# A change to a kernel

A Trainium2 kernel in Tile for eight cores. Each change is traced through the code before it is run; then its result is given, and at the end why.

## The inputs

From the reference program:

~~~python
D_MODEL = 1024
BATCH = 1
SEQ = 512
DEPTH = 2
GRID_W = 64
CTX_LEN = 256
N_EVEN = (DEPTH + 1) // 2
N_ODD = DEPTH // 2
HEAD_DIM = 64
ATT_HEADS = D_MODEL // (2 * HEAD_DIM)
KV_HEADS = ATT_HEADS // 4
Q_DIM = ATT_HEADS * HEAD_DIM
KV_DIM = KV_HEADS * HEAD_DIM
ATT_COLS = Q_DIM + 2 * KV_DIM
WINDOW = 128
BLOCK = 128
SPAN = BLOCK + 2 * WINDOW
AXIS_DIM = HEAD_DIM // 2
ROPE_BASE = 10000.0
RWKV_N = 64
RWKV_HEADS = D_MODEL // (2 * RWKV_N)
RWKV_DIM = RWKV_HEADS * RWKV_N
DECAY_LORA = 64
ICLR_LORA = 64
GATE_LORA = 128
RWKV_COLS = 3 * RWKV_DIM + DECAY_LORA + ICLR_LORA + GATE_LORA
RWKV_SPLITS = [RWKV_DIM, 2 * RWKV_DIM, 3 * RWKV_DIM,
               3 * RWKV_DIM + DECAY_LORA, 3 * RWKV_DIM + DECAY_LORA + ICLR_LORA]
IN_COLS = ATT_COLS + RWKV_COLS
FOURIER_GROUPS = 4
D_FF = 4 * D_MODEL
N_MOD = 6
NORM_EPS = 1e-6
GN_EPS = 64e-5
NEG_INF = -1e30
kernel_name = "hybrid_swa_rwkv7_fnet_dit"
~~~

The reference program's inputs, by name, type and shape, before any split over the cores:

~~~text
x: bfloat16 [1, 512, 1024]
c: bfloat16 [1, 1024]
ctx: bfloat16 [1, 256, 1024]
c_ctx: bfloat16 [1024]
ada_w: bfloat16 [2, 1024, 6144]
ada_b: bfloat16 [2, 6144]
norm1_g: bfloat16 [2, 1024]
norm2_g: bfloat16 [2, 1024]
mix_w_in: bfloat16 [1, 1024, 2560]
mix_w_out: bfloat16 [1, 1024, 1024]
attn_sink: bfloat16 [1, 8]
shift_mu_prev: bfloat16 [1, 1792]
shift_mu_next: bfloat16 [1, 1792]
decay_w0: bfloat16 [1, 2, 512]
decay_w2: bfloat16 [1, 2, 64, 512]
iclr_a0: bfloat16 [1, 2, 512]
iclr_a2: bfloat16 [1, 2, 64, 512]
gate_g2: bfloat16 [1, 128, 512]
key_kk: bfloat16 [1, 512]
key_ka: bfloat16 [1, 512]
bonus_rk: bfloat16 [1, 8, 64]
lnx_g: bfloat16 [1, 512]
lnx_b: bfloat16 [1, 512]
fourier_w_out: bfloat16 [1, 1024, 1024]
mlp_w1: bfloat16 [2, 1024, 4096]
mlp_w2: bfloat16 [2, 4096, 1024]
final_g: bfloat16 [1024]
~~~

## The kernel

This version passes the check below. Parts that the changes do not touch are left out, as marked.

~~~python
import math
from contextlib import ExitStack
import numpy as np
import ml_dtypes
import concourse.bass as bass
import concourse.tile as tile
from concourse import mybir
from concourse.kernels.custom_comms.mesh import (
    tile_mesh_allgather_device,
    tile_mesh_alltoall_device,
)
BF = mybir.dt.bfloat16
F32 = mybir.dt.float32
ALU = mybir.AluOpType
AF = mybir.ActivationFunctionType
AX = mybir.AxisListType
ALL = ("core_a", "core_b", "hbm")
G8 = [list(range(8))]
NEG = -1.0e30
def input_shard_spec():
    return {
        "c": (None, ALL),
        "c_ctx": (ALL,),
        "ada_w": (None, ALL, None),
        "attn_sink": (None, ALL),
        "decay_w0": (None, None, ALL),
        "decay_w2": (None, None, None, ALL),
        "iclr_a0": (None, None, ALL),
        "iclr_a2": (None, None, None, ALL),
        "gate_g2": (None, None, ALL),
        "key_kk": (None, ALL),
        "key_ka": (None, ALL),
        "bonus_rk": (None, ALL, None),
        "lnx_g": (None, ALL),
        "lnx_b": (None, ALL),
        "fourier_w_out": (None, None, ALL),
        "mlp_w1": (None, None, ALL),
        "mlp_w2": (None, ALL, None),
    }
def _consts():
    i = np.arange(128)
    eye = np.eye(128)
    same = (i[:, None] // 64) == (i[None, :] // 64)
    cols = {}
    cols["ident"] = eye
    sel = np.zeros((128, 34))
    for h in range(2):
        base = h * 17
        pick = [0, 1, 2, 7, 8, 9, 3 + h, 5 + h, 10 + h, 12 + h, 18, 19, 20, 21, 22, 14 + h, 16 + h]
        for j, r in enumerate(pick):
            sel[r, base + j] = 1.0
    cols["sel"] = sel
    cols["ones"] = np.ones((128, 128))
    cols["_a"] = np.zeros((128, 0))
    fold = lambda m: m[:, 0:64] + m[:, 64:128]
    cols["negi4"] = np.tile(fold(-eye), (1, 4))
    cols["blk1"] = same * 1.0
    rot = np.zeros((128, 128))
    for m in range(128):
        if m % 32 < 16:
            rot[m + 16, m] = -1.0
        else:
            rot[m - 16, m] = 1.0
    cols["rot"] = rot
    sh = np.zeros((128, 64))
    sh[64 + np.arange(64), np.arange(64)] = 1.0
    cols["shift"] = sh
    mi = i % 64
    lev = []
    for b in range(6):
# ... lines 71 to 73 left out
        fwd = blk & (t2[:, None] == 1) & (t2[None, :] == 0)
        lev.append(np.concatenate([fold(-(fwd * 1.0) - eye), fold(-(fwd.T * 1.0) - eye)], axis=1))
    cols["lev"] = np.concatenate(lev, axis=1)
    s, t = i[:, None], i[None, :]
    gm = []
    for d in range(2):
        strict = same & ((s < t) if d == 0 else (s > t))
        incl = same & ((s <= t) if d == 0 else (s >= t))
        gm.append(np.concatenate([fold(strict * 1.0), fold(incl * 1.0)], axis=1))
    cols["gm"] = np.concatenate(gm, axis=1)
    cols["mge"] = np.where(s >= t, 0.0, NEG)
    cols["mle"] = np.where(s <= t, 0.0, NEG)
    off, parts, o = {}, [], 0
    for k, v in cols.items():
        off[k] = (o, o + v.shape[1])
        o += v.shape[1]
        parts.append(v)
    cb = np.concatenate(parts, axis=1).astype(ml_dtypes.bfloat16)
    half = (i >= 64).astype(np.float64)
    al = -math.exp(-0.5)
    f = np.zeros((128, 8))
    f[:, 0] = np.where(half == 0, al, -al)
    f[:, 1] = -f[:, 0]
    f[:, 2] = al
    f[:, 4] = 1e-6
    f[:, 5] = 1e-12
    f[:, 6] = 64e-5
    f[:, 7] = 0.0
    tt = np.arange(512)
    inv = 10000.0 ** (-np.arange(0, 32, 2, dtype=np.float64) / 32)
    ang = np.zeros((128, 512))
    for m in range(128):
        pos = (tt // 64) if (m % 64) < 32 else (tt % 64)
        ang[m] = pos * inv[m % 16]
    cf = np.concatenate([f, np.cos(ang), np.sin(ang)], axis=1).astype(np.float32)
    a512 = 2 * np.pi * ((tt[:, None] * tt[None, :]) % 512) / 512
    hh, rr, jj = np.meshgrid(np.arange(2), np.arange(8), np.arange(32), indexing="ij")
    perm = (64 * rr + 32 * hh + jj).reshape(-1)
    ct = (np.stack([np.cos(a512), -np.sin(a512)]) / math.sqrt(512))[:, perm][:, :, perm]
    c2 = np.arange(256)
    a256 = 2 * np.pi * ((c2[:, None] * c2[None, :]) % 256) / 256
    cc = np.stack([np.cos(a256), np.sin(a256)]) / 16.0
    return cb, off, cf, ct.astype(ml_dtypes.bfloat16), cc.astype(ml_dtypes.bfloat16)
def bc(ap, n):
    return ap.unsqueeze(len(ap.shape)).to_broadcast([*ap.shape, n])
def bcm(ap, n):
    a = ap.unsqueeze(1)
    return a.to_broadcast([ap.shape[0], n, *ap.shape[1:]])
def kernel(tc: tile.TileContext, ins: dict, outs: list) -> None:
    nc = tc.nc
    pid = nc.partition_id()
    cb_np, off, cf_np, ct_np, cc_np = _consts()
    cb_d = nc.inline_tensor(cb_np, name="cb_c")
    cf_d = nc.inline_tensor(cf_np, name="cf_c")
    ct_d = nc.inline_tensor(ct_np, name="ct_c")
    cc_d = nc.inline_tensor(cc_np, name="cc_c")
    with (
        tc.psum_pool(name="psp", bufs=8) as psp,
        nc.allow_low_precision(reason="bf16 operands"),
        nc.allow_non_contiguous_dma(reason="column loads"),
        ExitStack() as top,
    ):
        _body(tc, nc, ins, outs, pid, off, cb_d, cf_d, ct_d, cc_d, psp, top)
def _body(tc, nc, ins, outs, pid, off, cb_d, cf_d, ct_d, cc_d, psp, top):
    v, s, g, pe = nc.vector, nc.scalar, nc.gpsimd, nc.tensor
    def pool(st, name):
        return st.enter_context(tc.sbuf_pool(name=name, bufs=1, reuse_waits="tile"))
    poolP = pool(top, "P")
    stM, stZ = ExitStack(), ExitStack()
# ... lines 143 to 145 left out
    def T(name, shape, dt=F32, tag=None, bufs=None):
        if tag:
            return cur[0].tile(shape, dt, name=name, tag=tag, bufs=bufs)
        return cur[0].tile(shape, dt, name=name)
    def TP(name, shape, dt=F32):
        return poolP.tile(shape, dt, name=name)
    def TM(name, shape, dt=F32, tag=None, bufs=None):
        if tag:
            return poolM.tile(shape, dt, name=name, tag=tag, bufs=bufs)
        return poolM.tile(shape, dt, name=name)
    def poolZ_tile(name, shape, dt=F32):
        return poolZ.tile(shape, dt, name=name)
    def F7(name):
        return poolM.tile([128, 768], F32, name=name, tag="f7", bufs=5)
    def PS(shape, dt=F32):
        return psp.tile(shape, dt, name="ps", tag="ps", bufs=5)
    def PA(shape, dt=F32):
        return psp.tile(shape, dt, name="pa", tag="pa", bufs=3)
    def mm(out, lhsT, rhs, start=True, stop=True):
        return pe.matmul(out, lhsT, rhs, start=start, stop=stop, skip_group_check=True)
    sy = nc.sync
    streams = iter(range(100))
    cT = poolZ_tile("cT", [128, 2], BF)
    xin = poolZ_tile("xin", [128, 6, 1024], BF)
    W = poolZ_tile("W", [128, 8, 384], BF)
    WA = TM("WA", [128, 8, 128], BF)
    WG = TM("WG", [128, 8, 128], BF)
# ... lines 173 to 176 left out
    sy.dma_start(out=aw[0][:], in_=ins["ada_w"][0][:, 0:2048])
    sy.dma_start(out=cT[:, 0:1], in_=ins["c"][0].unsqueeze(1))
    sy.dma_start(out=cT[:, 1:2], in_=ins["c_ctx"][:].unsqueeze(1))
    for P in range(6):
        if P == 2:
            CB = T("CB", list(cb_d.shape), BF)
            na = off["_a"][1]
            sy.dma_start(out=CB[:, 0:na], in_=cb_d[:, 0:na])
        src = ins["ctx"][0, P * 128 : (P + 1) * 128, :] if P < 2 else ins["x"][0, (P - 2) * 128 : (P - 1) * 128, :]
        sy.dma_start(out=xin[:, P], in_=src)
    def cst(name):
        a, b = off[name]
        return CB[:, a:b]
    ident, ones, blk1 = cst("ident"), cst("ones"), cst("blk1")
    wsrc = ins["mix_w_in"][0].rearrange("(k p) c -> p k c", p=128)
    grow = poolZ_tile("grow", [16, 128], BF)
# ... lines 193 to 196 left out
    mp, mn = ins["shift_mu_prev"][0], ins["shift_mu_next"][0]
    r_ = 0
    for src in (mp, mn):
        sy.dma_start(out=rows[r_ : r_ + 3, :], in_=src[0:1536].rearrange("(s h) -> s h", s=3)[:, bass.ds(pid * 64, 64)])
        sy.dma_start(out=rows[r_ + 3 : r_ + 7, :], in_=src[1536:1792].rearrange("(s h) -> s h", s=4))
        r_ += 7
    sy.dma_start(out=W[:, :, 128:256], in_=wsrc[:, :, 2304:2432])
    sy.dma_start(out=rows[14:16, :], in_=ins["decay_w0"][0])
# ... lines 205 to 215 left out
    CF = T("CF", list(cf_d.shape), F32)
    sy.dma_start(out=CF[:, 0:8], in_=cf_d[:, 0:8])
    fA, fN, fS, _, _, eps12, epsg = (CF[:, j : j + 1] for j in range(7))
    COS, SIN = CF[:, 8:520], CF[:, 520:1032]
    NV = 17
    wo = T("wo", [128, 8, 1024], BF)
    fw = T("fw", [128, 8, 128], BF)
    CC = T("CC", [128, 2, 2, 256], BF)
    w1, w2 = [None, None], [None, None]
    def load_mlp(l):
        w1[l] = T(f"w1_{l}", [128, 8, 512], BF)
        w2[l] = T(f"w2_{l}", [128, 4, 1024], BF)
        s1 = ins["mlp_w1"][l].rearrange("(k p) f -> p k f", p=128)
        s2_ = ins["mlp_w2"][l].rearrange("(f p) d -> p f d", p=128)
        for h in range(2):
            sy.dma_start(out=w1[l][:, 4 * h : 4 * h + 4], in_=s1[:, 4 * h : 4 * h + 4])
        for h in range(2):
            sy.dma_start(out=w2[l][:, 2 * h : 2 * h + 2], in_=s2_[:, 2 * h : 2 * h + 2])
    warm = TP("warm", [128, 1])
    v.memset(warm[:], 1.0)
# ... lines 236 to 251 left out
    m0g = poolZ_tile("m0g", [128, 8, 32])
    tile_mesh_allgather_device(tc, m0g[:], m0s[:], "R p f -> S p R f", replica_groups=G8, stream=next(streams))
    pv = PA([128, 112], BF)
    pe.transpose(pv[:, 0:16], grow[:], ident[0:16, 0:16])
    pe.transpose(pv[:, 16:112], abrow[:], ident[0:96, 0:96])
    gv = T("gv", [128, 40])
    ab = T("ab", [128, 96])
    msq = poolZ_tile("msq", [128, 8])
    ri = poolZ_tile("ri", [128, 6])
    def sumsq(P, c0_, c1_, j, act):
        if act:
            s.activation(sq[:, c0_:c1_], xin[:, P, c0_:c1_], AF.Square, scale=1.0 / 32, accum_out=msq[:, j : j + 1])
        else:
            v.tensor_tensor_reduce(sq2[:, c0_:c1_], xin[:, P, c0_:c1_], xin[:, P, c0_:c1_], 1.0 / 1024, 0.0, ALU.mult, ALU.add, msq[:, j : j + 1])
    pts = [(PS if k < 5 else PA)([128, 6, 128], BF) for k in range(8)]
    for pp in range(3):
        P0, P1 = 2 * pp, 2 * pp + 1
        sumsq(P0, 0, 1024, P0, pp == 2)
        if pp < 2:
            sumsq(P1, 0, 1024, P1, True)
        else:
            sumsq(P1, 0, 640, P1, True)
            sumsq(P1, 640, 1024, 6, False)
            v.tensor_tensor(msq[:, 5:6], msq[:, 5:6], msq[:, 6:7], op=ALU.add)
        s.activation(ri[:, P0 : P1 + 1], msq[:, P0 : P1 + 1], AF.Sqrt, bias=epsn)
        v.reciprocal(ri[:, P0 : P1 + 1], ri[:, P0 : P1 + 1])
        for P in (P0, P1):
            v.tensor_scalar(xin[:, P], xin[:, P], ri[:, P : P + 1], None, op0=ALU.mult)
            for k in range(8):
                pe.transpose(pts[k][:, P, :], xin[:, P, k * 128 : (k + 1) * 128], ident)
    s.copy(gv[:, 0:16], pv[:, 0:16])
    s.copy(ab[:], pv[:, 16:112])
# ... lines 284 to 291 left out
    xo = TM("xo", [64, 1024], BF)
# ... lines 293 to 306 left out
        src = ins["mix_w_out"][0][512 * h : 512 * h + 512, :].rearrange("(r j) n -> j r n", j=64)
# ... lines 308 to 324 left out
    if True:
# ... lines 326 to 330 left out
        GT = TM("GT", [128, 12, 128], BF)
        g.memset(GT[:], 0.0)
        QA = TM("QA", [128, 512], BF)
        KA = TM("KA", [128, 769], BF)
# ... lines 335 to 338 left out
        RT = TM("RT", [128, 2, 4, 128], BF)
        g.memset(RT[:], 0.0)
        SS = TM("SS", [128, 12, 64], BF)
# ... lines 342 to 359 left out
    def zmm(c, lo, hi):
        ps = PS([128, hi - lo])
        for k in range(8):
            mm(ps[:], (WA[:, k] if c == 0 else WG[:, k] if c == 640 else W[:, k, c - 128 : c]), hT[:, k, lo:hi], start=k == 0, stop=k == 7)
        return ps
    CTX = ((0, 256), (256, 768))
# ... lines 366 to 372 left out
        hp = slice(0, 64) if i == 3 else slice(64, 128)
# ... lines 374 to 377 left out
    def raw(c, lo, hi, o):
        ps = zmm(c, lo, hi)
        s.copy(o[:, lo:hi], ps[:])
    def shift_pe(zb, lo, hi, i):
        n = hi - lo
        ps = PS([128, n])
        mm(ps[:], dg[:, i], zb[:, lo:hi], stop=False)
        mm(ps[:, 1:n], dg[:, i + 1], zb[:, lo : hi - 1], start=False, stop=False)
        mm(ps[:, 0 : n - 1], dg[:, i + 2], zb[:, lo + 1 : hi], start=False, stop=True)
        return ps
# ... lines 388 to 391 left out
    ps = [zmm(256, lo, hi) for lo, hi in CTX]
# ... lines 393 to 395 left out
        ps = shift_pe(zlb, lo, hi, 0)
# ... lines 397 to 399 left out
    ps = zmm(128, 0, 256)
# ... lines 401 to 403 left out
        ps = PA([128, hi - lo])
# ... lines 405 to 408 left out
        ps = (PS if lo else PA)([128, hi - lo])
# ... lines 410 to 413 left out
        ps = zmm(128, 256, 768)
# ... lines 415 to 417 left out
    D = TM("D", [128, 12, 66])
# ... lines 419 to 428 left out
    eR = poolM.tile([128, 512], F32, name="eR", tag="f7", bufs=5)
# ... lines 430 to 432 left out
    for ps, lo, hi in pss_:
        s.activation(sa[:, lo:hi], ps[:], AF.Tanh, bias=vch[:, 0:1], scale=0.5)
    s.activation(c64(eI[:]), D[:, :, 1:65], AF.Exp, scale=fN)
    KR = TM("KR", [128, 6, 256], BF)
# ... lines 437 to 441 left out
    ps = PA([128, 6])
# ... lines 443 to 449 left out
    def uid(P, d):
        return d * 6 + P
    EP = [slice(0, 64), slice(64, 128)]
    gmc = cst("gm").rearrange("p (d a n) -> p d a n", d=2, a=2)
    MN = TM("MN", [128, 2, 6, 64], BF)
    MR = TM("MR", [128, 2, 4, 64], BF)
# ... lines 456 to 461 left out
    def gram(out, lhs, roff, d, p0, mask, PX, u0):
        n = 6 - p0
        ps = PX([128, n, 64])
        for P in range(p0, 6):
            for e in range(2):
                o_ = roff + 64 * e
                mm(ps[EP[e], P - p0], lhs[EP[d], P * 128 + 64 * e : P * 128 + 64 * e + 64], KR[EP[d], P, o_ : o_ + 64])
        v.tensor_tensor(out[:, u0 : u0 + n], ps[:], mask, op=ALU.mult)
# ... lines 470 to 488 left out
    def shift_v():
        for lo, hi in CTX:
            s.copy(zvb[:, lo:hi], shift_pe(zVb, lo, hi, 9)[:])
    def shift_r():
        ps = shift_pe(zRb, 256, 768, 6)
        v.tensor_tensor(KR[:, 2:6, 128:256], p2(ps[:]), p2(eR[:]), op=ALU.mult)
        v.scalar_tensor_tensor(rk[hi_], ps[hi_], vc[hi_, 12:13], k2[hi_, 256:768], op0=ALU.mult, op1=ALU.mult)
    def shift_g():
        s.activation(sgt[:], shift_pe(zGb, 256, 768, 12)[:], AF.Tanh, scale=0.5)
    def after(i, f):
        with tc.issue_after(i.ins):
            f()
# ... lines 501 to 511 left out
    GD = [(0, 0, 0, 0), (0, 0, 1, 1), (1, 1, 1, 1)]
# ... lines 513 to 563 left out
    def rotary():
        pr = PA([128, 512])
        mm(pr[:], cst("rot"), zA[:, 256:768])
        t1 = poolM.tile([128, 512], F32, name="t1", tag="f7", bufs=5)
        t2 = poolM.tile([128, 512], F32, name="t2", tag="f7", bufs=5)
        g.tensor_tensor(t1[:], zA[:, 256:768], COS, op=ALU.mult)
        v.tensor_tensor(t2[:], pr[:], SIN, op=ALU.mult)
        v.tensor_tensor(qk[:], t1[:], t2[:], op=ALU.add)
    def keys():
        ps = PA([64, 256])
        mm(ps[:], cst("shift"), zA[:, 0:256])
        s.copy(KA[lo_, 0:256], ps[:])
        ps = PA([64, 512])
        mm(ps[:], cst("shift"), qk[:])
        s.copy(KA[lo_, 256:768], ps[:])
# ... lines 579 to 581 left out
        ps = PA([128, 384])
# ... lines 583 to 589 left out
        ps = PA([128, 256])
        mm(ps[:], q, KA[lo_, 0:256])
        v.tensor_reduce(mx[:, b, 1:2], ps[:], axis=AX.X, op=ALU.max)
    def max_rows():
        mxx = T("mxx", [128, 4])
        v.tensor_tensor(mxx[:], mx[:, :, 0], mx[:, :, 1], op=ALU.max)
        v.tensor_scalar(ngm[:], mxx[:], sk8[:], -1.0, op0=ALU.max, op1=ALU.mult)
        pr = PA([128, 512])
        for b in range(4):
            mm(pr[64:65, b * 128 : (b + 1) * 128], ngm[:, b : b + 1], ident)
        s.copy(QA[64:65, :], pr[64:65, :])
# ... lines 601 to 617 left out
        ps = PA([1, 512])
        mm(ps[:], KA[0:97, 768:769], QA[0:97, :])
        s.activation(psk[0:1, :], ps[:], AF.Exp, scale=0.125)
    def weighted():
        po = PA([128, 4, 65])
        for b in range(4):
            qs = slice(b * 128, (b + 1) * 128)
            for j in range(2):
                mm(po[:, b], pcx[:, j, qs], Vt[:, j, 0, :], start=j == 0, stop=False)
            mm(po[:, b, 64:65], psk[0:1, qs], ones[0:1, 0:1], start=False, stop=False)
            kbs = [kb for kb in (b - 1, b, b + 1) if 0 <= kb < 4]
            for kb in kbs:
                o_ = (b - max(kb - 1, 0)) * 128
                mm(po[:, b], pl[:, kb, o_ : o_ + 128], Vt[:, 2 + kb, 0, :], start=False, stop=kb == kbs[-1])
        return po
# ... lines 633 to 638 left out
    Gr = T("Gr", [128, 8, 2, 64], BF)
    def transposed(src, each):
        for h in range(3):
            ps = PA([128, 2, 128], BF)
            for q in range(2):
                pe.transpose(ps[:, q, :], src(2 * h + q), ident)
            each(h, ps)
    def rh_evac(h, ps):
        dst = RHu[:].rearrange("p (d a) n -> p d a n", d=2)[:, :, 2 * h : 2 * h + 2, 0:64]
        s.copy(dst, ps[:].rearrange("p q (d n) -> p d q n", d=2))
    def bn_evac(h, ps):
        for q in range(2):
            s.activation(Bn[:, 2 * h + q], ps[:, q], AF.Identity, scale=nn2[:, 2 * h + q : 2 * h + q + 1])
    m1s = [TP("m1sa", [128, 32]), TP("m1sb", [128, 48])]
    m1g = [TP("m1ga", [128, 8, 32]), TP("m1gb", [128, 8, 48])]
    def m1_part(i):
        m1 = PA([128, 16])
        for j in range(16):
            mm(m1[:, j : j + 1], aw[i + 1][:, j * 128 : (j + 1) * 128], sil[:, 0:1])
        o = m1s[0][:, 16 * i : 16 * i + 16] if i < 2 else m1s[1][:, 16 * i - 32 : 16 * i - 16]
        s.copy(o, m1[:])
    def m1_gather(i):
        tile_mesh_allgather_device(tc, m1g[i][:], m1s[i][:], "R p f -> S p R f", replica_groups=G8, stream=next(streams))
    def readout_grams():
        for d in range(2):
            gram(Gr[:, :, 0], Bc, 128, d, 2, MR[:, d], PA, 4 * d)
        for d in range(2):
            gram(Gr[:, :, 1], Kd, 128, d, 2, bcm(gmc[:, d, 1], 4), PA, 4 * d)
# ... lines 667 to 674 left out
        py = PA([128, 4, 64])
# ... lines 676 to 716 left out
    transposed(lambda P: Bc[:, P * 128 : (P + 1) * 128], bn_evac)
    transposed(lambda P: Kd[:, P * 128 : (P + 1) * 128], lambda h, ps: s.copy(Kt[:, 2 * h : 2 * h + 2], ps[:]))
    unit = [(P, d) for d in range(2) for P in range(6)]
    for gi in range(3):
        ps = PA([128, 4, 64])
        for j in range(4):
            u = 4 * gi + j
            for ep in EP:
                mm(ps[ep, j], Ak[ep, u], Vt[ep, unit[u][0], 1, 0:64])
        s.copy(RHu[:, 4 * gi : 4 * gi + 4, 64:128], ps[:])
    l_ = level_t(4)
    max_rows()
# ... lines 729 to 733 left out
    WU = T("WU", [128, 12, 128], BF)
    for gi in range(3):
        ps = PS([128, 4, 128])
        for j in range(4):
            for ep in EP:
                mm(ps[ep, j], Ttc[gi][ep, j], RHu[ep, 4 * gi + j])
        (v.tensor_copy if gi == 1 else s.copy)(WU[:, 4 * gi : 4 * gi + 4], ps[:])
    Hs = poolM.tile([128, 12, 64], F32, name="Hs", tag="f7", bufs=5)
    slotR = [1, 0, 5, 4, 3, 2]
    for e in range(2):
        ep = slice(64 * e, 64 * e + 64)
        i64 = ident[ep, ep]
        for d in range(2):
            dp = slice(64 * d, 64 * d + 64)
            par = e if d == 0 else 1 - e
            pg = PS([128, 6, 64])
            ph = PS([128, 6, 64])
            for P in range(6):
                j, u = (P if d == 0 else slotR[P]), uid(P, d)
                mm(pg[dp, j], WU[ep, u, 0:64], Bn[ep, P, dp], stop=False)
                mm(pg[dp, j], i64, i64, start=False, stop=True)
                mm(ph[dp, j], Bn[ep, P, dp], WU[ep, u, 64:128], stop=False)
                mm(ph[dp, j], Kt[ep, P, dp], Vt[ep, P, 1, 0:64], start=False, stop=True)
            s.copy(GT[dp].rearrange("p (a b) n -> p a b n", b=2)[:, :, par, 64 * d : 64 * d + 64], pg[dp])
            edv = ed[dp].rearrange("p (a b) -> p a b", b=2)[:, :, par]
            v.tensor_tensor(Hs[dp].rearrange("p (a b) n -> p a b n", b=2)[:, :, par, :], ph[dp], bc(edv, 64), op=ALU.mult)
    v.tensor_copy(SS[:, 1], Hs[:, 0])
    for i in range(1, 11):
        ps = PS([128, 64])
        mm(ps[:], GT[:, i], SS[:, i])
        v.scalar_tensor_tensor(SS[:, i + 1], ps[:], ed[:, i : i + 1], Hs[:, i], op0=ALU.mult, op1=ALU.add)
    py = readout_first()
    pb2 = PA([128, 512])
# ... lines 767 to 771 left out
    Gs = T("Gs", [128, 512])
    s.activation(Gs[hi_], pg2[hi_], AF.Identity, scale=vc[hi_, 13:14])
    Bs = T("Bs", [128, 512])
    v.scalar_tensor_tensor(Bs[hi_], bo[hi_], vc[hi_, 14:15], pg2[hi_], op0=ALU.add, op1=ALU.mult)
    scores()
    pv = PA([128, 24], BF)
    pe.transpose(pv[:], grow2[:], ident[0:24, 0:24])
    v.tensor_copy(gv[:, 16:40], pv[:])
    md = TP("md", [128, 80])
    def md_part(i):
        a_, n_ = (0, 32) if i == 0 else (32, 48)
        v.tensor_reduce(md[:, a_ : a_ + n_], m1g[i][:].rearrange("p r f -> p f r"), axis=AX.X, op=ALU.add)
        v.tensor_tensor(md[:, a_ : a_ + n_], md[:, a_ : a_ + n_], ab[:, 16 + a_ : 16 + a_ + n_], op=ALU.add)
    def sc_part(nm, a, gq):
        t_ = TP(nm, [128, 8])
        v.scalar_tensor_tensor(t_[:], md[:, a : a + 8], 1.0, gv[:, gq : gq + 8], op0=ALU.add, op1=ALU.mult)
        return t_[:]
    gt1 = [md[:, 0:8], md[:, 48:56]]
    sh2 = [md[:, 8:16], md[:, 56:64]]
    gt2 = [md[:, 24:32], md[:, 72:80]]
    sh11 = md[:, 32:40]
    def mult8(nm, a_, b_):
        o = TP(nm, [128, 8])
        v.tensor_tensor(o[:], a_, b_, op=ALU.mult)
        return o[:]
    one = TP("one", [1, 1])
    v.memset(one[:], 1.0)
    gfin = gv[:, 32:40]
    shb = TP("shb", [128, 3, 8], BF)
    md_part(0)
    s20 = sc_part("s20", 16, 16)
    gs = [mult8("gs0", gt1[0], s20)]
    v.tensor_copy(shb[:, 0], sh2[0])
    def shift_bias(l):
        ps = PA([128, 4])
        for f in range(4):
            for k in range(8):
                mm(ps[:, f : f + 1], w1[l][:, k, f * 128 : (f + 1) * 128], shb[:, l, k : k + 1], start=k == 0, stop=k == 7)
        o = TP(f"sb{l}", [128, 4])
        v.tensor_copy(o[:], ps[:])
        return o
    for P in range(2, 6):
        for e in range(2):
            j = 2 * (P - 2) + e
            es = slice(64 * e, 64 * e + 64)
            mm(py[es, P - 2], RT[:, 0, P - 2, es], SS[:, 4 + j], start=False, stop=False)
            last_py = mm(py[es, P - 2], RT[:, 1, P - 2, es], SS[:, 11 - j], start=False, stop=True)
    cat = T("cat", [128, 512], BF)
    with tc.issue_after(last_py.ins):
        po = weighted()
    bst = T("bst", [128, 4, 6])
    mv = T("mv", [128, 4, 2])
    for P in range(4):
        v.bn_stats(bst[:, P], py[:, P])
    s.activation(warm[:], bst[:, 0, 0:1], AF.Sqrt, scale=0.0, bias=epsn)
    for P in range(4):
        v.bn_aggr(mv[:, P], bst[:, P])
    sd = T("sd", [128, 4])
    s.activation(sd[:], mv[:, :, 1], AF.Sqrt, bias=epsg)
    v.reciprocal(sd[:], sd[:])
    nmd = T("nmd", [128, 4])
    v.scalar_tensor_tensor(nmd[:], mv[:, :, 0], -1.0, sd[:], op0=ALU.mult, op1=ALU.mult)
    yts = [T("yta", [128, 2, 64], BF), T("ytb", [128, 2, 64], BF)]
    for P in range(4):
        if P % 2:
            s.activation(yts[1][:, P // 2], py[:, P], AF.Identity, scale=sd[:, P : P + 1], bias=nmd[:, P : P + 1])
        else:
            last_yt = v.tensor_scalar(yts[0][:, P // 2], py[:, P], mv[:, P, 0:1], sd[:, P : P + 1], op0=ALU.subtract, op1=ALU.mult)
    pty = PS([128, 512], BF)
    for P in range(4):
        last_gn = pe.transpose(pty[hi_, P * 128 : (P + 1) * 128], yts[P % 2][:, P // 2], ident)
    with tc.issue_after(last_yt.ins):
        rz = T("rz", [128, 4])
        v.reciprocal(rz[:], po[:, :, 64])
        ao = T("ao", [128, 4, 64], BF)
        v.tensor_tensor(ao[:], po[:, :, 0:64], bc(rz[:], 64), op=ALU.mult)
        pto = PA([64, 512], BF)
        for b in range(4):
            pe.transpose(pto[:, b * 128 : (b + 1) * 128], ao[:, b], ident)
        s.copy(cat[lo_], pto[:])
    yg = T("yg", [128, 512])
    v.tensor_tensor(yg[hi_], pty[hi_], Gs[hi_], op=ALU.mult)
    v.tensor_tensor(cat[hi_], yg[hi_], Bs[hi_], op=ALU.add)
    rec = TP("rec", [128, 8, 64], BF)
    tile_mesh_alltoall_device(tc, rec[:], cat[:].rearrange("p (r t) -> p r t", r=8), replica_groups=G8, stream=next(streams))
    xT = TP("xT", [128, 512])
    pt = PA([128, 8, 64], BF)
    for k in range(8):
        pe.transpose(pt[:, k, :], xo[:, k * 128 : (k + 1) * 128], ident[0:64, 0:64])
    s.copy(xT[:], pt[:].rearrange("p k t -> p (k t)"))
    with tc.issue_after(last_gn.ins):
        sb0 = shift_bias(0)
    WCS = TP("WCS", [128, 8, 256], BF)
    def fourier_weights():
        for q in range(4):
            for m in range(2):
                ps = PA([128, 2, 128])
                for w in range(2):
                    for kk_ in range(2):
                        mm(ps[:, w], CC[:, w, kk_, m * 128 : (m + 1) * 128], fw[:, 2 * q + kk_, :], start=kk_ == 0, stop=kk_ == 1)
                s.copy(WCS[:, 2 * q + m, :], ps[:].rearrange("p a b -> p (a b)"))
    with tc.issue_after(last_gn.ins):
        for i in (2, 3, 4):
            m1_part(i)
    m1_gather(1)
    stS.close()
    stM.close()
    cur[0] = pool(top, "Q")
    CT = T("CT", [128, 2, 4, 512], BF)
    sy.dma_start(out=CT[:], in_=ct_d[:, :, :].rearrange("w (k p) n -> p w k n", p=128))
    load_mlp(1)
    def k3(ap):
        return ap.rearrange("p (k t) -> p k t", k=8)
    def halves(ap):
        return [k3(ap)[:, :, 32 * h : 32 * h + 32] for h in range(2)]
    def rsqrt(x_, nm):
        q_ = T(nm + "q", [128, 8, 32], BF, "q_", 2)
        s.activation(q_[:], x_, AF.Square)
        ps = PA([128, 32])
        for k in range(8):
            mm(ps[:], onesd[:], q_[:, k], start=k == 0, stop=k == 7)
        r_ = T(nm + "r", [128, 32])
        s.activation(r_[:], ps[:], AF.Sqrt, bias=epsn)
        v.reciprocal(r_[:], r_[:])
        return r_
    last_st0 = [None]
    def stage(i, h, y, x_, sx=None, kmajor=False):
        nm = f"st{i}{h}"
        hs = T(nm + "h", [128, 8, 32], BF if i < 3 else F32, "hs" if i < 3 else "hsf", 2)
        xo = T(nm + "x", [128, 8, 32], F32, "xo", 4)
        if i == 0:
            t1_ = T(nm + "a", [128, 8, 32], F32, "ta", 2)
            v.tensor_tensor(t1_[:], y, bc(gs[0], 32), op=ALU.mult)
            v.tensor_tensor(hs[:], t1_[:], sx, op=ALU.add)
            t2_ = T(nm + "b", [128, 8, 32], F32, "tb", 2)
            v.tensor_tensor(t2_[:], y, bc(gt1[0], 32), op=ALU.mult)
            last_st0[0] = v.tensor_tensor(xo[:], t2_[:], x_, op=ALU.add)
        else:
            v.tensor_tensor(xo[:], y, x_, op=ALU.add)
            v.tensor_tensor(hs[:], xo[:], bc(scales[i], 32), op=ALU.mult)
        if i < 3:
            hg = T(nm + "g", [128, 8, 8, 32], BF, "hg", 4)
            if kmajor:
                tile_mesh_allgather_device(tc, hg[:], hs[:], "R p k t -> S p k R t", replica_groups=G8, stream=next(streams))
            else:
                tile_mesh_allgather_device(tc, hg[:].rearrange("p r k t -> p r (k t)"), hs[:].rearrange("p k t -> p (k t)"), "R p f -> S p R f", replica_groups=G8, stream=next(streams))
        r_ = rsqrt(xo[:], nm)
        if i == 3:
            return hs, r_
        rg = T(nm + "rg", [128, 256], F32, "rg", 4)
        tile_mesh_allgather_device(tc, rg[:].rearrange("p (r t) -> p r t", r=8), r_[:], "R p f -> S p R f", replica_groups=G8, stream=next(streams))
        return hg, rg, xo
    last_w2 = [None]
    def mlp_half(l, h, hg, rg, sb):
        nm = f"ml{l}{h}"
        hid = T(nm + "hid", [128, 4, 256], BF, "hid", 2)
        for fp in range(2):
            ps = PS([128, 2, 256])
            for a_ in range(2):
                f = 2 * fp + a_
                for k in range(8):
                    mm(ps[:, a_], w1[l][:, k, f * 128 : (f + 1) * 128], hg[:, :, k, :], start=k == 0, stop=k == 7)
            nr = T(f"{nm}nr{fp}", [128, 2, 256], F32, "nr", 2)
            v.tensor_tensor(nr[:], ps[:], bcm(rg[:], 2), op=ALU.mult)
            rl = T(f"{nm}rl{fp}", [128, 2, 256], F32, "rl", 2)
            for a_ in range(2):
                f = 2 * fp + a_
                s.activation(rl[:, a_], nr[:, a_], AF.Relu, bias=sb[:, f : f + 1])
            v.tensor_tensor(hid[:, 2 * fp : 2 * fp + 2], rl[:], rl[:], op=ALU.mult)
        snd = T(nm + "snd", [128, 8, 8, 32], BF, "snd", 2)
        pss = [PS([128, 2, 256]) for _ in range(4)]
        for fp in range(2):
            for d in range(8):
                for f in (2 * fp, 2 * fp + 1):
                    last_w2[0] = mm(pss[d // 2][:, d % 2], w2[l][:, f, d * 128 : (d + 1) * 128], hid[:, f], start=f == 0 and d % 2 == 0, stop=f == 3)
        gate = gt2[l]
        for k in range(8):
            src = pss[k // 2][:, k % 2].rearrange("p (r t) -> p r t", r=8)
            if k % 2:
                s.activation(snd[:, :, k, :], src, AF.Identity, scale=gate[:, k : k + 1])
            else:
                v.tensor_scalar(snd[:, :, k, :], src, gate[:, k : k + 1], None, op0=ALU.mult)
        rcv = T(nm + "rcv", [128, 8, 256], BF, "rcv", 2)
        tile_mesh_alltoall_device(tc, rcv[:], snd[:].rearrange("p r k t -> p r (k t)"), replica_groups=G8, stream=next(streams))
        return rcv
    def total(rcv):
        ps = PA([128, 8, 32])
        for r in range(8):
            mm(ps[:].rearrange("p a b -> p (a b)"), ident, rcv[:, r], start=r == 0, stop=r == 7)
        return ps[:]
    sx0 = T("sx0", [128, 512])
    v.tensor_tensor(k3(sx0[:]), k3(xT[:]), bc(s20, 64), op=ALU.mult)
    ps = PS([128, 512])
    for d in range(8):
        for r in range(8):
            last_wo = mm(ps[:, d * 64 : (d + 1) * 64], wo[:, r, d * 128 : (d + 1) * 128], rec[:, r], start=r == 0, stop=r == 7)
    with tc.issue_after(last_wo.ins):
        fourier_weights()
    st0 = [stage(0, h, halves(ps[:])[h], halves(xT[:])[h], halves(sx0[:])[h]) for h in range(2)]
    with tc.issue_after(last_st0[0].ins):
        md_part(1)
        s21 = sc_part("s21", 64, 24)
        s11 = sc_part("s11", 40, 8)
        gown = TP("gown", [128, 1])
        v.tensor_copy(gown[:], md[:, bass.ds(48 + pid, 1)])
        v.tensor_copy(shb[:, 1], sh2[1])
        v.tensor_copy(shb[:, 2], sh11)
    scales = [s20, s11, s21, gfin]
    m0_ = [mlp_half(0, h, st0[h][0], st0[h][1], sb0) for h in range(2)]
    with tc.issue_after(last_w2[0].ins):
        sb1 = shift_bias(1)
        ps = PA([128, 1])
        for k in range(8):
            mm(ps[:], WCS[:, k, 0:128], shb[:, 2, k : k + 1], start=k == 0, stop=k == 7)
        ysh = T("ysh", [128, 1])
        v.tensor_scalar(ysh[:], ps[:], math.sqrt(512.0), gown[:], op0=ALU.mult, op1=ALU.mult)
    st1 = [stage(1, h, total(m0_[h]), st0[h][2][:], kmajor=True) for h in range(2)]
    U = T("U", [128, 4, 256], BF)
    for h in range(2):
        hg, rg = st1[h][0], st1[h][1]
        hk = hg[:].rearrange("p k r t -> p k (r t)")
        pc_ = PA([128, 2])
        for j in range(2):
            mm(pc_[:, j : j + 1], rg[0:1, 128 * j : 128 * j + 128], one[:])
        rc = T(f"rc{h}", [128, 2])
        v.tensor_copy(rc[:], pc_[:])
        ps = PS([128, 2, 256])
        for j in range(2):
            for k in range(8):
                mm(ps[:, j], hk[:, k, 128 * j : 128 * j + 128], WCS[:, k, :], start=k == 0, stop=k == 7)
            s.activation(U[:, 2 * h + j], ps[:, j], AF.Identity, scale=rc[:, j : j + 1])
    st2 = []
    frs = []
    for h in range(2):
        ps = PS([128, 256])
        for t in range(4):
            for w in range(2):
                mm(ps[:], U[:, t, w * 128 : (w + 1) * 128], CT[:, w, t, 256 * h : 256 * h + 256], start=t == 0 and w == 0, stop=t == 3 and w == 1)
        fy = T(f"fy{h}", [128, 8, 32], BF)
        s.activation(fy[:].rearrange("p r t -> p (r t)"), ps[:], AF.Identity, scale=gown[:])
        if h == 0:
            s.activation(fy[:, 0, 0:1], ps[:, 0:1], AF.Identity, scale=gown[:], bias=ysh[:])
        fr = T(f"fr{h}", [128, 8, 32], BF)
        tile_mesh_alltoall_device(tc, fr[:], fy[:], replica_groups=G8, stream=next(streams))
        frs.append(fr)
    st2 = [stage(2, h, frs[h][:], st1[h][2][:]) for h in range(2)]
    m1_ = [mlp_half(1, h, st2[h][0], st2[h][1], sb1) for h in range(2)]
    for h in range(2):
        o_, r_ = stage(3, h, total(m1_[h]), st2[h][2][:])
        ob = T(f"ob{h}", [128, 8, 32], BF)
        v.tensor_tensor(ob[:], o_[:], bcm(r_[:], 8), op=ALU.mult)
        pt = PA([128, 2, 128], BF)
        for k in range(8):
            hp = slice(32 * (k // 2), 32 * (k // 2) + 32)
            pe.transpose(pt[hp, k % 2, :], ob[:, k], ident)
        ot = T(f"ot{h}", [128, 256], BF)
        s.copy(ot[:], pt[:].rearrange("p a b -> p (a b)"))
        og = T(f"og{h}", [128, 8, 256], BF)
        tile_mesh_allgather_device(tc, og[:], ot[:], "R p f -> S p R f", replica_groups=G8, stream=next(streams))
        for q in range(4):
            dst = outs[0][0].rearrange("(r z t) (q f) -> z q t r f", t=32, z=2, q=4)[h, q]
            (nc.sync if q % 2 else nc.scalar).dma_start(out=dst, in_=og[32 * q : 32 * q + 32])
~~~

## The check

Each version is built for the chip and then run in the instruction-level simulator with its race detector on. The run must end, and the outputs must be finite and agree with the reference within bounds. A version can fail by a data race, a semaphore race, a deadlock, NaN or inf, wrong values, a read of memory that it has not written, or a refusal by the build. The simulator fills memory that was never written with NaN and refuses most reads of bytes that still belong to an earlier tile. Tile gives a tile its slot at its first write; tiles of one tag take their slots in the order in which the code first writes them, while other ready work may be reordered; a deadlock over slots is found when the kernel is built. The race detector takes semaphore waits and drains, with what follows from them, as order. Queue order serves between TensorE's matmuls and transposes, except in the row-tile case below; on another engine it does not order a compute instruction's write after an earlier compute instruction's read, whatever the distance. It also counts as data races, when nothing orders them, two engines on one PSUM bank and 32-partition quadrant, reads included; two matmuls from different row tiles of one tiling mode into one bank and quadrant; and two Pool instructions in which different Q7 cores both read or both write the same 16 partitions, the cores being counted from each operand's start partition. A wait on an engine's compute instruction covers its earlier compute instructions. Most reads of SBUF or PSUM bytes last written under another tensor's name are refused, padding included.

## Change 1, to the kernel above

~~~diff
--- before.py
+++ after.py
@@ -17,6 +17,7 @@
 ALL = ("core_a", "core_b", "hbm")
 G8 = [list(range(8))]
 NEG = -1.0e30
+PIECES = ((0, 16), (16, 32), (48, 16))
 def input_shard_spec():
     return {
         "c": (None, ALL),
@@ -107,8 +108,7 @@
         ang[m] = pos * inv[m % 16]
     cf = np.concatenate([f, np.cos(ang), np.sin(ang)], axis=1).astype(np.float32)
     a512 = 2 * np.pi * ((tt[:, None] * tt[None, :]) % 512) / 512
-    hh, rr, jj = np.meshgrid(np.arange(2), np.arange(8), np.arange(32), indexing="ij")
-    perm = (64 * rr + 32 * hh + jj).reshape(-1)
+    perm = np.concatenate([(64 * np.arange(8)[:, None] + o + np.arange(n)[None, :]).reshape(-1) for o, n in PIECES])
     ct = (np.stack([np.cos(a512), -np.sin(a512)]) / math.sqrt(512))[:, perm][:, :, perm]
     c2 = np.arange(256)
     a256 = 2 * np.pi * ((c2[:, None] * c2[None, :]) % 256) / 256
@@ -882,80 +882,87 @@
     load_mlp(1)
     def k3(ap):
         return ap.rearrange("p (k t) -> p k t", k=8)
-    def halves(ap):
-        return [k3(ap)[:, :, 32 * h : 32 * h + 32] for h in range(2)]
-    def rsqrt(x_, nm):
-        q_ = T(nm + "q", [128, 8, 32], BF, "q_", 2)
+    def rsqrt(x_, nm, n):
+        q_ = T(nm + "q", [128, 8, n], BF)
         s.activation(q_[:], x_, AF.Square)
-        ps = PA([128, 32])
+        ps = PA([128, n])
         for k in range(8):
             mm(ps[:], onesd[:], q_[:, k], start=k == 0, stop=k == 7)
-        r_ = T(nm + "r", [128, 32])
+        r_ = T(nm + "r", [128, n])
         s.activation(r_[:], ps[:], AF.Sqrt, bias=epsn)
         v.reciprocal(r_[:], r_[:])
         return r_
-    last_st0 = [None]
-    def stage(i, h, y, x_, sx=None, kmajor=False):
-        nm = f"st{i}{h}"
-        hs = T(nm + "h", [128, 8, 32], BF if i < 3 else F32, "hs" if i < 3 else "hsf", 2)
-        xo = T(nm + "x", [128, 8, 32], F32, "xo", 4)
-        if i == 0:
-            t1_ = T(nm + "a", [128, 8, 32], F32, "ta", 2)
-            v.tensor_tensor(t1_[:], y, bc(gs[0], 32), op=ALU.mult)
-            v.tensor_tensor(hs[:], t1_[:], sx, op=ALU.add)
-            t2_ = T(nm + "b", [128, 8, 32], F32, "tb", 2)
-            v.tensor_tensor(t2_[:], y, bc(gt1[0], 32), op=ALU.mult)
-            last_st0[0] = v.tensor_tensor(xo[:], t2_[:], x_, op=ALU.add)
+    def gather_h(nm, hs, n, kmajor=False):
+        if kmajor:
+            hg = T(nm, [128, 8, 8, n], BF)
+            tile_mesh_allgather_device(tc, hg[:], hs, "R p k t -> S p k R t", replica_groups=G8, stream=next(streams))
         else:
-            v.tensor_tensor(xo[:], y, x_, op=ALU.add)
-            v.tensor_tensor(hs[:], xo[:], bc(scales[i], 32), op=ALU.mult)
-        if i < 3:
-            hg = T(nm + "g", [128, 8, 8, 32], BF, "hg", 4)
-            if kmajor:
-                tile_mesh_allgather_device(tc, hg[:], hs[:], "R p k t -> S p k R t", replica_groups=G8, stream=next(streams))
-            else:
-                tile_mesh_allgather_device(tc, hg[:].rearrange("p r k t -> p r (k t)"), hs[:].rearrange("p k t -> p (k t)"), "R p f -> S p R f", replica_groups=G8, stream=next(streams))
-        r_ = rsqrt(xo[:], nm)
-        if i == 3:
-            return hs, r_
-        rg = T(nm + "rg", [128, 256], F32, "rg", 4)
-        tile_mesh_allgather_device(tc, rg[:].rearrange("p (r t) -> p r t", r=8), r_[:], "R p f -> S p R f", replica_groups=G8, stream=next(streams))
-        return hg, rg, xo
-    last_w2 = [None]
-    def mlp_half(l, h, hg, rg, sb):
+            hg = T(nm, [128, 8, 8, n], BF)
+            tile_mesh_allgather_device(tc, hg[:].rearrange("p r k t -> p r (k t)"), hs.rearrange("p k t -> p (k t)"), "R p f -> S p R f", replica_groups=G8, stream=next(streams))
+        return hg
+    def gather_r(nm, r_, n):
+        rg = T(nm, [128, 8, n])
+        tile_mesh_allgather_device(tc, rg[:], r_, "R p f -> S p R f", replica_groups=G8, stream=next(streams))
+        return rg
+    def pc(ap, h):
+        o, n = PIECES[h]
+        return ap[:, :, o : o + n]
+    def w1_part(l, h, hg, rgp, sb):
+        n = PIECES[h][1]
+        N = 8 * n
+        A = 512 // N
         nm = f"ml{l}{h}"
-        hid = T(nm + "hid", [128, 4, 256], BF, "hid", 2)
-        for fp in range(2):
-            ps = PS([128, 2, 256])
-            for a_ in range(2):
-                f = 2 * fp + a_
+        hid = T(nm + "hid", [128, 4, N], BF, f"hid{h}", 1)
+        for fp in range(4 // A):
+            ps = PS([128, A, N])
+            for a_ in range(A):
+                f = A * fp + a_
                 for k in range(8):
-                    mm(ps[:, a_], w1[l][:, k, f * 128 : (f + 1) * 128], hg[:, :, k, :], start=k == 0, stop=k == 7)
-            nr = T(f"{nm}nr{fp}", [128, 2, 256], F32, "nr", 2)
-            v.tensor_tensor(nr[:], ps[:], bcm(rg[:], 2), op=ALU.mult)
-            rl = T(f"{nm}rl{fp}", [128, 2, 256], F32, "rl", 2)
-            for a_ in range(2):
-                f = 2 * fp + a_
+                    last = mm(ps[:, a_], w1[l][:, k, f * 128 : (f + 1) * 128], hg[:, :, k, :], start=k == 0, stop=k == 7)
+            nr = T(f"{nm}nr{fp}", [128, A, N], F32, "nr", 2)
+            v.tensor_tensor(nr[:].rearrange("p a (r t) -> p a r t", r=8), ps[:].rearrange("p a (r t) -> p a r t", r=8), bcm(rgp, A), op=ALU.mult)
+            rl = T(f"{nm}rl{fp}", [128, A, N], F32, "rl", 2)
+            for a_ in range(A):
+                f = A * fp + a_
                 s.activation(rl[:, a_], nr[:, a_], AF.Relu, bias=sb[:, f : f + 1])
-            v.tensor_tensor(hid[:, 2 * fp : 2 * fp + 2], rl[:], rl[:], op=ALU.mult)
-        snd = T(nm + "snd", [128, 8, 8, 32], BF, "snd", 2)
-        pss = [PS([128, 2, 256]) for _ in range(4)]
+            v.tensor_tensor(hid[:, A * fp : A * fp + A], rl[:], rl[:], op=ALU.mult)
+        return hid, last
+    def w2_part(l, h, hid):
+        n = PIECES[h][1]
+        N = 8 * n
+        A = 512 // N
+        nm = f"ml{l}{h}"
+        snd = T(nm + "snd", [128, 8, 8, n], BF, f"snd{h}", 1)
+        pss = [PS([128, A, N]) for _ in range(8 // A)]
         for fp in range(2):
             for d in range(8):
                 for f in (2 * fp, 2 * fp + 1):
-                    last_w2[0] = mm(pss[d // 2][:, d % 2], w2[l][:, f, d * 128 : (d + 1) * 128], hid[:, f], start=f == 0 and d % 2 == 0, stop=f == 3)
+                    last = mm(pss[d // A][:, d % A], w2[l][:, f, d * 128 : (d + 1) * 128], hid[:, f], start=f == 0 and d % A == 0, stop=f == 3)
         gate = gt2[l]
-        for k in range(8):
-            src = pss[k // 2][:, k % 2].rearrange("p (r t) -> p r t", r=8)
-            if k % 2:
-                s.activation(snd[:, :, k, :], src, AF.Identity, scale=gate[:, k : k + 1])
+        for q in range(8 // A):
+            src = pss[q][:].rearrange("p a (r t) -> p a r t", r=8)
+            if q % 2 == 0:
+                dst = snd[:].rearrange("p r k t -> p k r t")[:, A * q : A * q + A]
+                v.tensor_tensor(dst, src, gate[:, A * q : A * q + A].unsqueeze(2).unsqueeze(3).to_broadcast([128, A, 8, n]), op=ALU.mult)
             else:
-                v.tensor_scalar(snd[:, :, k, :], src, gate[:, k : k + 1], None, op0=ALU.mult)
-        rcv = T(nm + "rcv", [128, 8, 256], BF, "rcv", 2)
+                for a_ in range(A):
+                    k = A * q + a_
+                    s.activation(snd[:, :, k, :], src[:, a_], AF.Identity, scale=gate[:, k : k + 1])
+        rcv = T(nm + "rcv", [128, 8, N], BF)
         tile_mesh_alltoall_device(tc, rcv[:], snd[:].rearrange("p r k t -> p r (k t)"), replica_groups=G8, stream=next(streams))
-        return rcv
-    def total(rcv):
-        ps = PA([128, 8, 32])
+        return rcv, last
+    def mlp(l, hgs, rgs, sb):
+        hid = [None] * 3
+        rcv = [None] * 3
+        hid[0], _ = w1_part(l, 0, hgs[0], rgs[0], sb)
+        hid[1], _ = w1_part(l, 1, hgs[1], rgs[1], sb)
+        rcv[0], _ = w2_part(l, 0, hid[0])
+        hid[2], _ = w1_part(l, 2, hgs[2], rgs[2], sb)
+        rcv[1], _ = w2_part(l, 1, hid[1])
+        rcv[2], last = w2_part(l, 2, hid[2])
+        return rcv, last
+    def total(rcv, n):
+        ps = PA([128, 8, n])
         for r in range(8):
             mm(ps[:].rearrange("p a b -> p (a b)"), ident, rcv[:, r], start=r == 0, stop=r == 7)
         return ps[:]
@@ -967,8 +974,20 @@
             last_wo = mm(ps[:, d * 64 : (d + 1) * 64], wo[:, r, d * 128 : (d + 1) * 128], rec[:, r], start=r == 0, stop=r == 7)
     with tc.issue_after(last_wo.ins):
         fourier_weights()
-    st0 = [stage(0, h, halves(ps[:])[h], halves(xT[:])[h], halves(sx0[:])[h]) for h in range(2)]
-    with tc.issue_after(last_st0[0].ins):
+    y0 = k3(ps[:])
+    hg0 = []
+    for h, (o, n) in enumerate(PIECES):
+        t1_ = T(f"st0{h}a", [128, 8, n])
+        v.tensor_tensor(t1_[:], pc(y0, h), bc(gs[0], n), op=ALU.mult)
+        hs = T(f"st0{h}h", [128, 8, n], BF)
+        v.tensor_tensor(hs[:], t1_[:], pc(k3(sx0[:]), h), op=ALU.add)
+        hg0.append(gather_h(f"hg0{h}", hs[:], n))
+    t2_ = T("st0b", [128, 8, 64])
+    v.tensor_tensor(t2_[:], y0, bc(gt1[0], 64), op=ALU.mult)
+    x0 = T("x0", [128, 8, 64])
+    last_x0 = v.tensor_tensor(x0[:], t2_[:], k3(xT[:]), op=ALU.add)
+    rg0 = gather_r("rg0", rsqrt(x0[:], "st0", 64)[:], 64)
+    with tc.issue_after(last_x0.ins):
         md_part(1)
         s21 = sc_part("s21", 64, 24)
         s11 = sc_part("s11", 40, 8)
@@ -976,58 +995,85 @@
         v.tensor_copy(gown[:], md[:, bass.ds(48 + pid, 1)])
         v.tensor_copy(shb[:, 1], sh2[1])
         v.tensor_copy(shb[:, 2], sh11)
-    scales = [s20, s11, s21, gfin]
-    m0_ = [mlp_half(0, h, st0[h][0], st0[h][1], sb0) for h in range(2)]
-    with tc.issue_after(last_w2[0].ins):
+    rcv, last_w2 = mlp(0, hg0, [pc(rg0[:], h) for h in range(3)], sb0)
+    with tc.issue_after(last_w2.ins):
         sb1 = shift_bias(1)
         ps = PA([128, 1])
         for k in range(8):
             mm(ps[:], WCS[:, k, 0:128], shb[:, 2, k : k + 1], start=k == 0, stop=k == 7)
         ysh = T("ysh", [128, 1])
         v.tensor_scalar(ysh[:], ps[:], math.sqrt(512.0), gown[:], op0=ALU.mult, op1=ALU.mult)
-    st1 = [stage(1, h, total(m0_[h]), st0[h][2][:], kmajor=True) for h in range(2)]
+    x1 = T("x1", [128, 8, 64])
     U = T("U", [128, 4, 256], BF)
-    for h in range(2):
-        hg, rg = st1[h][0], st1[h][1]
+    CS = T("CS", [128, 4])
+    ut = 0
+    for h, (o, n) in enumerate(PIECES):
+        v.tensor_tensor(pc(x1[:], h), total(rcv[h], n), pc(x0[:], h), op=ALU.add)
+        hs = T(f"st1{h}h", [128, 8, n], BF)
+        v.tensor_tensor(hs[:], pc(x1[:], h), bc(s11, n), op=ALU.mult)
+        hg = gather_h(f"hg1{h}", hs[:], n, True)
+        rgp = gather_r(f"rg1{h}", rsqrt(pc(x1[:], h), f"st1{h}", n)[:], n)
         hk = hg[:].rearrange("p k r t -> p k (r t)")
-        pc_ = PA([128, 2])
-        for j in range(2):
-            mm(pc_[:, j : j + 1], rg[0:1, 128 * j : 128 * j + 128], one[:])
-        rc = T(f"rc{h}", [128, 2])
-        v.tensor_copy(rc[:], pc_[:])
-        ps = PS([128, 2, 256])
-        for j in range(2):
+        rk_ = rgp[:].rearrange("p r t -> p (r t)")
+        for j in range(n // 16):
+            ps = PS([128, 256])
             for k in range(8):
-                mm(ps[:, j], hk[:, k, 128 * j : 128 * j + 128], WCS[:, k, :], start=k == 0, stop=k == 7)
-            s.activation(U[:, 2 * h + j], ps[:, j], AF.Identity, scale=rc[:, j : j + 1])
-    st2 = []
+                last_u = mm(ps[:], hk[:, k, 128 * j : 128 * j + 128], WCS[:, k, :], start=k == 0, stop=k == 7)
+            pc_ = PA([128, 1])
+            with tc.issue_after(last_u.ins):
+                mm(pc_[:], rk_[0:1, 128 * j : 128 * j + 128], one[:])
+            v.tensor_copy(CS[:, ut : ut + 1], pc_[:])
+            s.activation(U[:, ut], ps[:], AF.Identity, scale=CS[:, ut : ut + 1])
+            ut += 1
+    fys = [T("fya", [128, 8, 16], BF), T("fyb", [128, 8, 48], BF)]
     frs = []
-    for h in range(2):
-        ps = PS([128, 256])
-        for t in range(4):
+    c_ = 0
+    for h, (o, n) in enumerate(PIECES):
+        N = 8 * n
+        ps = PS([128, N])
+        for t_ in range(4):
             for w in range(2):
-                mm(ps[:], U[:, t, w * 128 : (w + 1) * 128], CT[:, w, t, 256 * h : 256 * h + 256], start=t == 0 and w == 0, stop=t == 3 and w == 1)
-        fy = T(f"fy{h}", [128, 8, 32], BF)
-        s.activation(fy[:].rearrange("p r t -> p (r t)"), ps[:], AF.Identity, scale=gown[:])
+                mm(ps[:], U[:, t_, w * 128 : (w + 1) * 128], CT[:, w, t_, c_ : c_ + N], start=t_ == 0 and w == 0, stop=t_ == 3 and w == 1)
+        c_ += N
+        dst = fys[0][:] if h == 0 else fys[1][:, :, o - 16 : o - 16 + n]
+        s.activation(dst, ps[:].rearrange("p (r t) -> p r t", r=8), AF.Identity, scale=gown[:])
         if h == 0:
-            s.activation(fy[:, 0, 0:1], ps[:, 0:1], AF.Identity, scale=gown[:], bias=ysh[:])
-        fr = T(f"fr{h}", [128, 8, 32], BF)
-        tile_mesh_alltoall_device(tc, fr[:], fy[:], replica_groups=G8, stream=next(streams))
-        frs.append(fr)
-    st2 = [stage(2, h, frs[h][:], st1[h][2][:]) for h in range(2)]
-    m1_ = [mlp_half(1, h, st2[h][0], st2[h][1], sb1) for h in range(2)]
-    for h in range(2):
-        o_, r_ = stage(3, h, total(m1_[h]), st2[h][2][:])
-        ob = T(f"ob{h}", [128, 8, 32], BF)
-        v.tensor_tensor(ob[:], o_[:], bcm(r_[:], 8), op=ALU.mult)
-        pt = PA([128, 2, 128], BF)
-        for k in range(8):
-            hp = slice(32 * (k // 2), 32 * (k // 2) + 32)
-            pe.transpose(pt[hp, k % 2, :], ob[:, k], ident)
-        ot = T(f"ot{h}", [128, 256], BF)
-        s.copy(ot[:], pt[:].rearrange("p a b -> p (a b)"))
-        og = T(f"og{h}", [128, 8, 256], BF)
-        tile_mesh_allgather_device(tc, og[:], ot[:], "R p f -> S p R f", replica_groups=G8, stream=next(streams))
-        for q in range(4):
-            dst = outs[0][0].rearrange("(r z t) (q f) -> z q t r f", t=32, z=2, q=4)[h, q]
-            (nc.sync if q % 2 else nc.scalar).dma_start(out=dst, in_=og[32 * q : 32 * q + 32])
+            s.activation(fys[0][:, 0, 0:1], ps[:, 0:1], AF.Identity, scale=gown[:], bias=ysh[:])
+        if h != 1:
+            fr = T(f"fr{h}", [128, 8, 16 if h == 0 else 48], BF)
+            tile_mesh_alltoall_device(tc, fr[:], fys[h // 2][:], replica_groups=G8, stream=next(streams))
+            frs.append(fr)
+    x2 = T("x2", [128, 8, 64])
+    hg2 = []
+    for h, (o, n) in enumerate(PIECES):
+        if h == 0:
+            v.tensor_tensor(x2[:, :, 0:16], frs[0][:], x1[:, :, 0:16], op=ALU.add)
+        elif h == 1:
+            v.tensor_tensor(x2[:, :, 16:64], frs[1][:], x1[:, :, 16:64], op=ALU.add)
+        hs = T(f"st2{h}h", [128, 8, n], BF)
+        v.tensor_tensor(hs[:], pc(x2[:], h), bc(s21, n), op=ALU.mult)
+        hg2.append(gather_h(f"hg2{h}", hs[:], n))
+    rg2 = gather_r("rg2", rsqrt(x2[:], "st2", 64)[:], 64)
+    rcv, _ = mlp(1, hg2, [pc(rg2[:], h) for h in range(3)], sb1)
+    nd = 0
+    for h, (o, n) in enumerate(PIECES):
+        x3 = T(f"x3{h}", [128, 8, n])
+        v.tensor_tensor(x3[:], total(rcv[h], n), pc(x2[:], h), op=ALU.add)
+        r_ = rsqrt(x3[:], f"st3{h}", n)
+        hf = T(f"st3{h}h", [128, 8, n])
+        v.tensor_tensor(hf[:], x3[:], bc(gfin, n), op=ALU.mult)
+        ob = T(f"ob{h}", [128, 8, n], BF)
+        v.tensor_tensor(ob[:], hf[:], bcm(r_[:], 8), op=ALU.mult)
+        og = gather_h(f"og{h}", ob[:], n, True)
+        ogk = og[:].rearrange("p k r t -> p k (r t)")
+        nr_ = 128 // n
+        for c in range(n // 16):
+            ot = T(f"ot{h}{c}", [128, 1024], BF)
+            for e in range(2):
+                pt = PA([128, 4, 128], BF)
+                for k in range(4):
+                    pe.transpose(pt[:, k, :], ogk[:, 4 * e + k, 128 * c : 128 * c + 128], ident)
+                (s.copy if e else v.tensor_copy)(ot[:, 512 * e : 512 * e + 512], pt[:].rearrange("p k f -> p (k f)"))
+            dst = outs[0][0].rearrange("(r t) f -> r t f", t=64)[nr_ * c : nr_ * c + nr_, o : o + n, :]
+            (nc.sync if nd % 2 else nc.scalar).dma_start(out=dst, in_=ot[:])
+            nd += 1
~~~

### Trace

1. The diff, in order.
   - `PIECES = ((0,16),(16,32),(48,16))` is added, and `perm` is rebuilt from it (rows and columns of `ct`).
   - `halves` goes, and `rsqrt` takes `n` with untagged tiles.
   - `stage` is split into `gather_h`, `gather_r` and `pc`.
   - `mlp_half` becomes `w1_part`, `w2_part` and `mlp`, with tags `hid{h}` and `snd{h}` (one buffer) and `nr`/`rl` (two). `total` takes `n`.
   - The stage-0 block becomes three gathers and one `rg0`; `md_part(1)` is queued after `last_x0`.
   - The Fourier block uses `x1`, `U`, `CS`, `fys`, `frs`, with an `issue_after(last_u.ins)`.
   - `x2` and the second MLP follow. The output now gathers `ob`, transposes it into `ot` and stores from there.

2. Token permutation. Piece 0 gives 64r+t, t<16: 128 entries. Piece 1 gives 64r+16+t, t<32: 256 entries. Piece 2 gives 64r+48+t: 128 entries. The sum is 512. Does `U[:, ut]` follow the same order? `n // 16` is 1, 2, 1, so `ut` runs 0, 1–2, 3. Each tile takes 128 columns of `(r t)`, which is exactly the order of `perm`. `CT[:, w, t_, c_:c_+N]` has `c_` = 0, 128, 384 and ends at 512. Rows and columns agree.

3. Fourier send. For h=0 `dst` is `fys[0][:]` (8×16). For h=1 it is columns 0:32 of `fyb`, and for h=2 columns 32:48. The exchange is skipped at h=1, and `fys[1]` is sent at h=2 after both parts are written; `h // 2` is 0 and then 1. `frs[1]` has 48 columns, and `x2[:, :, 16:64]` takes it whole. At h=2 `pc(x2[:],2)` reads columns 48:64, written at h=1. The bias `ysh` still reaches token zero alone, `fys[0][:,0,0:1]`. No unwritten column is left.

4. Shapes in `w1_part`. n=16: N=128, A=4, one trip. n=32: N=256, A=2, two trips. Each `ps` is 512 fp32, a whole bank of 2 KiB. `bcm(rgp, A)` makes [128,A,8,n] out of a [128,8,n] slice with row step 64: three free dimensions, as in the views of `nr` and `ps`. Only `ps` is a PSUM input, so the one-PSUM-input limit holds. Each `a_` group finishes its eight `k` before the next `start`. The Trainium skill's PSUM page says a `first_mm` clears the bank's bits and not its data, so finished columns survive.

5. Accumulation in `w2_part`. Could a later start wipe another group that is still open? For A=4, `start` falls at d=0 and d=4 with f=0; pss[0] holds d 0..3. At d=1, f=0 the bits of those columns are clear, so the product overwrites; f=1 adds. In `fp=1`, f=2 and 3 have no start and add. For A=2 the starts are at d=0,2,4,6. Each bank has exactly one start, its first matmul, and columns are disjoint. The sums are right.

6. Evacuation. Even `q`: `dst` is [128,A,8,n] with steps n, 8n, 1; the gate has steps 1, 0, 0. VectorE has one PSUM input. Odd `q`: ScalarE, one `a_` at a time. A=4 gives q=0 to VectorE and q=1 to ScalarE; A=2 alternates over four. One bank is thus read by one engine only, and the eight `k` are all covered (4q..4q+3, or 2q and 2q+1). `snd` is completely written before the exchange.

7. PSUM slots and order. In `mlp` the PS sequence is 1, 2, 2, 1, 4, 2 tiles over five slots. Does any release need a later allocation? A `w1_part` tile is freed by the multiply into `nr`; `nr` is freed by the Relus, `rl` by the square. A `w2_part` tile is freed by its evacuation into `snd{h}`. Layer 1's `hid0` waits only for layer 0's `w2_part(0)` reads, and its `snd0` only for layer 0's exchange. Every wait points backwards.

8. PA order in the Fourier loop: total, rsqrt, `pc_` per piece, three slots. `pc_` is held behind `last_u`, so `total(rcv[1])` may come after piece 0's gathers. Those depend on piece 0 only, on every core alike. `shift_bias(1)` comes after `last_w2`, the last matmul of piece 2; the totals follow it in the code. That is lost time, not a cycle.

9. Residual arithmetic. `hs` in stage 0 is y·gs+sx, and x0 is y·gt1+xT over 64 columns, as before. The scales become s20 (inside `gs` and `sx0`), `s11`, `s21` and `gfin`, as in the removed list; `s11` and `s21` are written in the block after `last_x0`, ahead of their readers. `rg1` is per piece, and `rk_[0:1,128j:128j+128]` picks the tokens in the order of `hk`. `total` with 8·n columns yields `(k t)`, matching `w2_part`.

10. Output. `og` is [128,k,r,t], and each transpose moves 128 tokens of feature block 4e+k to columns 512e+128k of `ot`. The `pt` bank holds 4×128 bf16, 1024 bytes, all written. n=16: `nr_`=8, c=0, rows r 0..7, t 16. n=32: `nr_`=4, c=0 and 1, rows 0..3 and 4..7. Four stores cover 512 tokens once each. The source is [128,1024] while `dst` is [nr_,n,1024]: equal counts and equal element order. Would the build insist on equal ranks? The DMA page describes copies whose two sides have their dims split differently, so the hardware allows it; the printed lines do not show the builder's own check. This stays a small open risk.

11. Space. Main Q-pool bytes after the change:
   - `CT` 8192, layer-1 weights 16384, gathers of h and output 32768, `rg` 6144, `hid` 4096;
   - `nr`+`rl` 8192, `snd` 8192, `rcv` 16384, squares 4096;
   - residual, stage and `t1_`/`t2_` tiles 17408, `ot` 8192;
   - `fys`+`frs` 2048, `ob` 1024, `U` 2048, `sx0` 2048.

   The sum is 137216, and small tiles add roughly 1 KiB. The known survivors `wo`, `fw`, `CC`, the layer-0 weights, `CB` and `CF` add about 45 KB, and the other P tiles shown about 10 KB. That is near 190 KiB against the skill's usable 208 KiB. Other survivors depend on left-out lines, so the full total cannot be formed; nothing shown exceeds the limit.

12. Streams. The changed part asks for 25 where it asked for 20, out of 100 numbers. Each call takes a fresh one, and all cores run the same list. Received tiles now have their own slots, which removes reuse instead of adding it.

13. Weighing. Indices, accumulation, slots and orders close. The riskiest new access is the store of `ot` through a `dst` of another rank, closed as to values by `nr_ * c` and `o : o + n`, which cover every token once; after it come the space total and the added streams. The forecast is a pass.

Verdict before the run: it passes the check (chance of passing: 76 in 100).

### Result

The version passed the check.

## Why change 1 passed

A near version read memory that it had not written, or went out of bounds:

~~~text
concourse.bass_interp.WorkerFailure: Worker process crashed during simulation: 1 (exit code 1), 2 (exit code 1), 3 (exit code 1), 4 (exit code 1), 5 (exit code 1), 6 (exit code 1), 7 (exit code 1), 8 (exit code 1)
Worker 1 raised ValueError: ot00_3060: access pattern [[16384, 8], [1, 16384]] at element offset 0, with 2-byte elements, spans bytes [0, 32768) of each partition, counted from the tensor's first byte there, but the tensor's bytes there are [0, 2048). On trn2 a run past the end does not wrap into the next partition: it lands on whatever is allocated after the tensor in the same one. Keep the access inside the tensor, or allocate one tensor that covers the whole range
[cut]
~~~

From that version to this one:

~~~diff
--- before.py
+++ after.py
@@ -1076,4 +1076,4 @@
                 (s.copy if e else v.tensor_copy)(ot[:, 512 * e : 512 * e + 512], pt[:].rearrange("p k f -> p (k f)"))
             dst = outs[0][0].rearrange("(r t) f -> r t f", t=64)[nr_ * c : nr_ * c + nr_, o : o + n, :]
-            (nc.sync if nd % 2 else nc.scalar).dma_start(out=dst, in_=ot[:].rearrange("(r t) f -> r t f", t=n))
+            (nc.sync if nd % 2 else nc.scalar).dma_start(out=dst, in_=ot[:])
             nd += 1
~~~

The easiest place to break was the output store. `ot` is `[128, 1024]`, 128 tokens on 128 partitions, while `dst` is `[nr_, n, 1024]` in DRAM. The changed line passes `in_=ot[:]`, so partitions stay in dim 0 of the SBUF side and only the DRAM side carries the split into rows and tokens. Both sides list 131072 elements in the same order (row, token, feature).

The near version differs in that line alone: it wrote `ot[:].rearrange("(r t) f -> r t f", t=n)`. Its message names `ot00` with the pattern `[[16384, 8], [1, 16384]]`. For n=16 that is 8 leading entries spaced 16 rows of 1024 apart, then 16·1024 elements run along one partition: 32768 bytes where the tile has 2048. The rule stands in the message and in the Trainium skill's DMA page: an SBUF operand takes its partition from dim 0 only, and a later dim stays inside that partition's row. On the chip such a store would read whatever lies behind `ot` (not run).

The rest held as well: each `w2_part` bank has one `start`, on its first matmul, and `fys[1]` is sent only after pieces 1 and 2 have both written it.

The trace in hindsight. Step 10 decided it: it singled out the store, with equal counts and order on both sides, but left the rank question open; the run settles that the build accepts `ot[:]` against a three-dim `dst`. It did not give the rule that an SBUF side must keep partitions in dim 0.

Step 12's count holds: the old tail asks for 4+2+4+2+4+2+2 = 20 streams and the new for 3+1+3+6+2+3+1+3+3 = 25, five more.

Step 11's survivors and total rest partly on left-out lines; the build's acceptance settles the space doubt. The pass also settles the slot order of steps 7 and 8.

To carry over. When a DMA reshapes tokens between SBUF and DRAM, check that the SBUF side keeps its partitions in dim 0 alone and that any split into rows and tokens is made on the DRAM side.
